# A change to a kernel

A Trainium2 kernel in Tile. Each change is traced through the code before it is run; then its result is given, and at the end why.

## The inputs

From the reference program:

~~~python
D_MODEL = 1024
BATCH = 1
SEQ = 512
DEPTH = 2
N_MIXERS = 2
N_RWKV_LAYERS = (DEPTH + 1) // 2
N_GMLP_LAYERS = DEPTH // 2
N_MEM = 256
RWKV_HEAD = 64
RWKV_HEADS = D_MODEL // RWKV_HEAD
LORA_DECAY = 64
LORA_AAA = 64
LORA_GATE = 160
GN_EPS = 64e-5
GMLP_CHUNK = 128
GMLP_WIDTH = 2 * D_MODEL
GMLP_GROUP_DIM = 128
GMLP_GROUPS = GMLP_WIDTH // GMLP_GROUP_DIM
XATTN_HEADS = 4
XATTN_HEAD_DIM = D_MODEL // XATTN_HEADS
D_FF = 2816
RMS_EPS = 1e-6
kernel_name = "rwkv7_gmlp_interleaved_macaron_memxattn"
~~~

The reference program's inputs, by name, type and shape:

~~~text
x: float32 [1, 512, 1024]
mem: float32 [1, 256, 1024]
mem_norm: float32 [1024]
mem_w_kv: float32 [1024, 2048]
ffn1_norm: float32 [2, 1024]
ffn1_w_in: float32 [2, 1024, 5632]
ffn1_w_out: float32 [2, 2816, 1024]
mix_norm: float32 [2, 1024]
xattn_norm: float32 [2, 1024]
xattn_wq: float32 [2, 1024, 1024]
xattn_wo: float32 [2, 1024, 1024]
ffn2_norm: float32 [2, 1024]
ffn2_w_in: float32 [2, 1024, 5632]
ffn2_w_out: float32 [2, 2816, 1024]
rwkv_mu: float32 [1, 6, 1024]
rwkv_w_rkv: float32 [1, 1024, 3072]
rwkv_w0: float32 [1, 1024]
rwkv_w1: float32 [1, 1024, 64]
rwkv_w2: float32 [1, 64, 1024]
rwkv_a0: float32 [1, 1024]
rwkv_a1: float32 [1, 1024, 64]
rwkv_a2: float32 [1, 64, 1024]
rwkv_g1: float32 [1, 1024, 160]
rwkv_g2: float32 [1, 160, 1024]
rwkv_k_k: float32 [1, 1024]
rwkv_k_a: float32 [1, 1024]
rwkv_r_k: float32 [1, 16, 64]
rwkv_ln_w: float32 [1, 1024]
rwkv_ln_b: float32 [1, 1024]
rwkv_w_o: float32 [1, 1024, 1024]
gmlp_w_uv: float32 [1, 1024, 4096]
gmlp_v_norm: float32 [1, 2048]
gmlp_w_s: float32 [1, 16, 128, 128]
gmlp_b_s: float32 [1, 16, 128]
gmlp_w_o: float32 [1, 2048, 1024]
final_norm: float32 [1024]
~~~

## The kernel

This version passes the check below. Parts that the changes do not touch are left out, as marked.

~~~python
import math
from contextlib import ExitStack
import numpy as np
import concourse.bass as bass
import concourse.tile as tile
from concourse import mybir
F32 = mybir.dt.float32
F32R = mybir.dt.float32r
AF = mybir.ActivationFunctionType
ALU = mybir.AluOpType
PSUM = bass.MemoryType.PSUM
DRAM = bass.MemoryType.DRAM
P = 128
C = 1024
T = 512
NT = T // P
KC = C // P
NF = 22
NMEM = 256
N_L1 = KC * 288
# ... lines 21 to 23 left out
RMS_EPS = 1e-6
# ... lines 25 to 30 left out
FFN_GROUPS = (range(0, 6), range(6, 14), range(14, 22))
class Trunk:
    def __init__(self, ctx, tc, ins, out, plan):
        self.tc, self.nc, self.ins, self.out = tc, tc.nc, ins, out
        self.ctx = ctx
        self.plan = plan
        self.defer, self.after, self.done = [], [], []
        nc = self.nc
        self.const = ctx.enter_context(tc.tile_pool(name="const", bufs=1))
        self.dram = ctx.enter_context(tc.tile_pool(name="dram", bufs=1, space=DRAM))
        self.small = ctx.enter_context(tc.tile_pool(name="small", bufs=2))
        self.con = self.const.tile([P, NCON], F32, name="con")
        self.cols = self.const.tile([P, NCOL, KC], F32, name="cols")
        self.mhalf = self.const.tile([P, 32], F32, name="mhalf")
        nc.gpsimd.memset(self.mhalf, -0.5)
        self.ident = self.con[:, I_ID : I_ID + P]
# ... lines 47 to 52 stand in the diff
        if side:
            kw["side"] = side
        if space:
            kw["space"] = space
        return stack.enter_context(self.tc.tile_pool(**kw))
    def open_w(self, stack, raw, split, side=None):
        self.wraw = self.pool(stack, "wraw", raw, side)
        self.wspl = self.pool(stack, "wspl", split, side)
    def open_main(self, stack):
        self.psp = self.pool(stack, "psp", 8, space=PSUM)
        self.ahp = self.pool(stack, "ahp", 2)
        self.xp = self.pool(stack, "xp", 1)
        self.t2 = self.pool(stack, "t2", 2)
        self.tA = self.pool(stack, "tA", 2)
        self.gp = self.pool(stack, "gp", 1)
        self.alp = self.pool(stack, "alp", 2)
    def psum(self):
        return self.psp.tile([P, 512], F32, tag="ps", name="ps")
    def act_tile(self, name):
        hi = self.ahp.tile([P, KC, T], F32R, tag="a_hi", name=name + "_hi")
        lo = self.alp.tile([P, KC, T], F32R, tag="a_lo", name=name + "_lo")
        return hi, lo
    def split(self, hi, lo, src, eng=None):
        r = [self.nc.scalar.copy(hi, src)]
        for i in range(0, hi.shape[-1], 512) if eng is self.nc.gpsimd else ():
            s = slice(i, i + 512)
            eng.tensor_tensor(lo[:, s], src[:, s], hi[:, s].bitcast(F32), ALU.subtract)
        if eng is not self.nc.gpsimd:
            r.append(self.nc.vector.tensor_tensor(lo, src, hi.bitcast(F32), ALU.subtract))
        return r
    def wload(self, src, n=1024, eng=None, pool=None):
        raw = (pool or self.wraw).tile([P, n], F32, tag="raw", name="wraw")
        self.nc.sync.dma_start(raw, src)
        hi = self.wspl.tile([P, n], F32R, tag="whi", name="whi")
        lo = self.wspl.tile([P, n], F32R, tag="wlo", name="wlo")
        with ExitStack() as st:
            for i in self.after:
# ... lines 90 to 100 stand in the diff
                ps[:, n0:n1],
                [q[:, k * P : (k + 1) * P] for q in w],
# ... lines 103 to 108 stand in the diff
        for nb in range(nbs):
            ps = [self.psum() for _ in range(nt)]
            st = stag if nb == nbs - 1 else nch if lead and nb == 0 else 0
            def step(t, ch, w):
                for a in range(2):
                    k = 2 * ch + a
                    self.mm3(
                        ps[t],
                        [q[:, k, t * P : (t + 1) * P] for q in act],
                        [q[:, a * 512 : (a + 1) * 512] for q in w],
                        k == 0,
                        k == nk - 1,
                    )
            for ch in range(nch - st):
                before.get((nb, ch), lambda: None)()
                w = self.wload(src(nb, ch))
                for t in range(nt):
                    step(t, ch, w)
            ws = [self.wload(src(nb, ch)) for ch in range(nch - st, nch)] if nb or not early else early
            if first and nb == 0:
                first()
            for t in range(nt):
                for i, w in enumerate(ws):
                    step(t, nch - st + i, w)
                if self.defer and st and (nb or t >= lead - 1 or not lead):
                    self.flush(1)
                evac(t, nb, ps[t])
    def bcast_row(self, pool, row, n, tag):
        t = pool.tile([P, n], F32, tag=tag, name=tag)
        self.nc.scalar.dma_start(t, row.partition_broadcast(P))
        return t
    def sumsq(self, src, n, eps, prev=None):
        nc = self.nc
        for i in range(0, src.shape[-1], 512):
            junk = self.t2.tile([P, 512], F32, tag="t2b", name="junk")
            ss = self.small.tile([P, 1], F32, tag="ss", bufs=4, name="ss")
            nc.scalar.activation(junk, src[:, i : i + 512], AF.Square, accum_out=ss)
            ms = self.small.tile([P, 1], F32, tag="ms", bufs=8, name="ms")
            nc.vector.tensor_scalar(ms, ss, 1.0 / n, eps if prev is None else prev, ALU.mult, ALU.add)
            prev = ms
        return prev
    def rsqrt(self, ms):
        rs = self.small.tile([P, 1], F32, tag="rs", bufs=4, name="rs")
        self.nc.gpsimd.tensor_tensor(rs, ms, self.mhalf[:, 0:1], ALU.pow)
        return rs
    def rstd(self, src, n, eps):
        return self.rsqrt(self.sumsq(src, n, eps))
    def norm_t(self, src, gain, dst, ms=None, xn=None):
        nc = self.nc
        ms = self.sumsq(src, C, RMS_EPS) if ms is None else self.sumsq(src[:, 512:], C, RMS_EPS, ms)
        rs = self.rsqrt(ms)
        xn = self.tA.tile([P, 1024], F32, tag="xn", name="xn") if xn is None else xn
        for h in range(2):
            s = slice(h * 512, (h + 1) * 512)
            nc.vector.scalar_tensor_tensor(xn[:, s], src[:, s], rs, gain[:, s], ALU.mult, ALU.mult)
        def transposes():
            for h in range(2):
                ps = self.psum()
                for j in range(4):
                    k = 4 * h + j
# ... lines 169 to 179 stand in the diff
            self.nc.sync.dma_start(self.x[:, t, :], src[t])
    def begin(self, i):
        kind = self.plan[i][0]
        if kind == "final":
# ... lines 184 to 189 stand in the diff
            self.hT = self.r1.tile([P, KC, T + 1], F32, tag="h", name="hT")
            self.nc.gpsimd.memset(self.hT[:, :, 0:1], 0.0)
            self.pre = self.r1.tile([P, N_L1 + C], F32, tag="L", name="pre")
            with self.later(0):
# ... lines 194 to 199 stand in the diff
        src = self.x[:, t, :]
        if kind == "final":
            ms = self.sumsq(src, C, RMS_EPS) if ms is None else self.sumsq(src[:, 512:], C, RMS_EPS, ms)
            rs = self.rsqrt(ms)
            y = self.tA.tile([P, 1024], F32, tag="xn", name="y")
            for h in range(2):
                s = slice(h * 512, (h + 1) * 512)
                nc.vector.scalar_tensor_tensor(y[:, s], src[:, s], rs, self.gain[:, s], ALU.mult, ALU.mult)
                nc.sync.dma_start(self.out[t * P : (t + 1) * P, s], y[:, s])
            return lambda: None
        elif kind == "rwkv":
            nc.sync.dma_start(self.x_scr[t], src)
            def dst(h, ps):
# ... lines 213 to 219 stand in the diff
            if scale == 1.0:
                self.nc.vector.tensor_tensor(xs, ps, xs, ALU.add)
            else:
                self.nc.vector.scalar_tensor_tensor(xs, ps, scale, xs, ALU.mult, ALU.add)
            if final and nb == 0:
                if t == 0:
                    self.begin(nxt)
                mss[t] = self.sumsq(xs, C, RMS_EPS)
            if final and nb == 1:
                self.defer.append(self.norm_next(nxt, t, mss[t]))
        mss = {}
        return evac
    def later(self, i):
        return self.tc.issue_after(self.done[i].ins) if self.done else ExitStack()
    def flush(self, n=None):
        for _ in range(len(self.defer) if n is None else n):
            self.defer.pop(0)()
    def ffn(self, l, which, nxt):
        nc = self.nc
        w_in = self.ins[f"ffn{which}_w_in"][l]
        w_out = self.ins[f"ffn{which}_w_out"][l]
        nT = self.nT
        def finish(hT, j, pg, pu):
            s = self.t2.tile([P, T], F32, tag="t2a", name="silu")
            nc.scalar.activation(s, pg, AF.Silu)
            h = self.t2.tile([P, T], F32, tag="t2b", name="h")
            nc.vector.tensor_tensor(h, pu, s, ALU.mult)
            self.done = self.split(hT[0][:, j, :], hT[1][:, j, :], h)
        for gi, fs in enumerate(FFN_GROUPS):
# ... lines 249 to 277 stand in the diff
                hT,
                lambda nb, ch: w_out[nb, c0 + ch],
                len(fs) // 2,
                self.add_x(0.5, last, nxt),
                stag=len(fs) // 2 if last else 0,
            )
# ... lines 284 to 293 stand in the diff
                nc.scalar.copy(o, ps)
                d = self.m_scr[h].rearrange("p (k t) -> p k t", k=4)
                nc.scalar.dma_start(d[:, :, t * P : (t + 1) * P], o)
            self.defer.append(self.norm_t(m, gain, dst, xn=m))
    def mem_load(self):
        mT = self.r1.tile([P, 2, KC, NMEM], F32R, tag="h", name="mT")
        for i in range(4):
            raw = self.wraw.tile([P, 512], F32, tag="raw", name="mraw")
            self.nc.sync.dma_start(raw, self.m_scr[i // 2][:, (i % 2) * 512 : (i % 2) * 512 + 512])
            self.split(*[mT[:, j, 2 * i : 2 * i + 2, :].rearrange("p k t -> p (k t)") for j in range(2)], raw)
        self.mT = mT[:, 0], mT[:, 1]
    def mem_k(self):
        nc = self.nc
        src = lambda i: self.ins["mem_w_k"][i // 2][:, (i % 2) * 512 : (i % 2) * 512 + 512]
        ws = [self.wload(src(i), 512, pool=self.fraw) for i in range(2)]
        for i in range(2 * KC):
            f, h = divmod(i, 2)
            w = ws.pop(0)
            if i + 2 < 2 * KC:
                ws.append(self.wload(src(i + 2), 512, pool=self.fraw))
            if h == 0:
                ps = self.psum()
            for k in range(4):
                self.mm3(
# ... lines 318 to 321 left out
                    4 * h + k == KC - 1,
# ... lines 323 to 325 left out
            if h == 1:
                o = self.mst.tile([P, NMEM], F32, tag="kst", name="kst")
                nc.scalar.copy(o, ps[:, :NMEM])
                nc.sync.dma_start(self.kv_scr[f // 2][:, (f % 2) * 256 : (f % 2) * 256 + 256], o)
    def mem_v(self):
        nc = self.nc
        src = lambda i: self.ins["mem_w_v"][i // 8, i % 8 // 2][:, (i % 2) * 512 : (i % 2) * 512 + 512]
        ws = [self.wload(src(i), 512, pool=self.fraw) for i in range(2)]
        for i in range(2 * KC):
            nb, k = divmod(i, KC)
            w = ws.pop(0)
            if i + 2 < 2 * KC:
                ws.append(self.wload(src(i + 2), 512, pool=self.fraw))
            if k == 0:
                ps = [self.psum() for _ in range(2)]
            for t in range(2):
                self.mm3(ps[t], [q[:, k, t * P : (t + 1) * P] for q in self.mT], w, k == 0, k == KC - 1)
                yield
            if k == KC - 1:
                for t in range(2):
                    for j in range(2):
                        o = self.mst.tile([P, 256], F32, tag="kst", name="vst")
                        nc.scalar.copy(o, ps[t][:, j * 256 : (j + 1) * 256])
                        nc.sync.dma_start(self.kv_scr[2 * nb + j][:, 512 + t * 256 : 768 + t * 256], o)
    def attn(self, l, nxt):
        nc = self.nc
        wq, wo = self.ins["xattn_wq"][l], self.ins["xattn_wo"][l]
        nT = self.nT
        qT = self.act_tile("qT")
        with ExitStack() as st:
            ptp = self.pool(st, "ptp", 2)
            smp = self.pool(st, "smp", 4)
            kvp = self.pool(st, "kvp", 3)
            ws = [self.wload(wq[f]) for f in range(2)]
            pq = [self.psum() for _ in range(2)]
            for half in range(2):
                for f in range(2):
                    self.gemm_a(pq[f], ws[f], nT, half * 256, half * 256 + 256)
                self.flush()
            for f in range(2):
                self.split(qT[0][:, f, :], qT[1][:, f, :], pq[f])
            oT = self.act_tile("oT")
            kv = {}
            def scores(h):
                raw = self.wraw.tile([P, 1024], F32, tag="raw", name="kvraw")
                nc.sync.dma_start(raw, self.kv_scr[h])
                kv[h] = [kvp.tile([P, 1024], F32R, tag=f"kv{i}", name=f"kv{i}") for i in range(2)]
                self.split(*kv[h], raw)
                out = []
                for tp in range(2):
                    ps = self.psum()
                    ps3 = ps.rearrange("p (t m) -> p t m", t=2)
                    for ti in range(2):
                        t = 2 * tp + ti
                        for j in range(2):
                            self.mm3(
# ... lines 382 to 390 left out
                    nc.vector.tensor_scalar(nm, mx, -1.0 / 16.0, None, ALU.mult)
# ... lines 392 to 404 left out
                    for ti in range(2):
                        nc.vector.tensor_scalar(p[:, ti, :], p[:, ti, :], rc[:, ti : ti + 1], None, ALU.mult)
                    out.append(p)
                return out
            def turned(p):
                ph = ptp.tile([P, 2, T], F32R, tag="ph", name="ph")
                pl = ptp.tile([P, 2, T], F32R, tag="pl", name="pl")
                for mc in range(2):
                    ps = self.psum()
# ... lines 414 to 417 left out
                    self.split(ph[:, mc, :], pl[:, mc, :], ps)
                return ph, pl
            def values(h, ph, pl):
                for dc in range(2):
                    ps = self.psum()
                    for mc in range(2):
                        o = 512 + mc * 256 + dc * P
                        self.mm3(
                            ps, [q[:, o : o + P] for q in kv[h]], [ph[:, mc, :], pl[:, mc, :]], mc == 0, mc == 1
                        )
                    self.split(oT[0][:, 2 * h + dc, :], oT[1][:, 2 * h + dc, :], ps)
            pend = {}
            def do(*steps):
                for what, h in steps:
                    if what == "s":
                        pend[h] = scores(h)
                    elif what == "t":
                        pend[h] = turned(pend[h])
                    else:
                        values(h, *pend.pop(h))
            s, t, v = [[(what, h) for h in range(4)] for what in "stv"]
            woven = {3: s[:1], 4: t[:1], 5: (s[1], v[0]), 6: t[1:2], 7: (s[2], v[1])}
            for f in range(2, KC):
                ps = self.psum()
                self.gemm_a(ps, self.wload(wq[f]), nT)
                self.split(qT[0][:, f, :], qT[1][:, f, :], ps)
                do(*woven.get(f, ()))
            self.gemm_b(
                oT,
                lambda nb, ch: wo[nb, ch],
# ... lines 448 to 453 stand in the diff
        nc = self.nc
        ins = self.ins
        nT = self.nT
        with ExitStack() as st:
            vp = self.pool(st, "vp", 1)
            v = vp.tile([P, NT, HID], F32, name="v")
            ws = vp.tile([P, 16, P], F32, name="ws")
            bs = vp.tile([P, 16, P], F32, name="bs")
            nc.scalar.dma_start(ws, ins["gmlp_w_sT"])
            nc.scalar.dma_start(bs.rearrange("p g t -> p (g t)"), ins["gmlp_b_s"].partition_broadcast(P))
            nc.gpsimd.affine_select(
                ws, ws, pattern=[[0, 16], [1, P]], compare_op=ALU.is_ge, fill=0.0, base=0, channel_multiplier=-1
            )
            def evac_v(t, nb, ps):
                nc.scalar.activation(v[:, t, nb * 512 : (nb + 1) * 512], ps, AF.Gelu_apprx_tanh)
                if nb == 3:
                    rs = self.rstd(v[:, t, :], HID, RMS_EPS)
                    nc.vector.tensor_scalar(v[:, t, :], v[:, t, :], rs, None, ALU.mult)
            self.gemm_b(nT, lambda nb, ch: ins["gmlp_w_v"][nb, ch], 4, evac_v, nbs=4, lead=2)
            for half in range(2):
                us = self.act_tile("us")
                for j in range(8):
                    g = 8 * half + j
                    pu = self.psum()
                    self.gemm_a(pu, self.wload(ins["gmlp_w_u"][g]), nT)
                    u = self.t2.tile([P, T], F32, tag="t2a", name="u")
                    nc.scalar.activation(u, pu, AF.Gelu_apprx_tanh)
                    pv = self.psum()
                    for t in range(NT):
                        nc.tensor.matmul(
                            pv[:, t * P : (t + 1) * P],
                            v[:, t, g * P : (g + 1) * P],
                            ws[:, g, :],
# ... lines 487 to 489 left out
                    m = self.t2.tile([P, NT, P], F32, tag="t2b", name="m")
                    vn = self.cols[:, VN + g // 8, g % 8 : g % 8 + 1]
                    nc.vector.scalar_tensor_tensor(
# ... lines 493 to 495 left out
                        bs[:, g : g + 1, :].to_broadcast([P, NT, P]),
                        ALU.mult,
                        ALU.add,
                    )
                    m2 = m.rearrange("p c t -> p (c t)")
                    nc.vector.tensor_tensor(m2, m2, u, ALU.mult)
                    self.split(us[0][:, j, :], us[1][:, j, :], m2)
                self.gemm_b(
                    us,
                    lambda nb, ch: ins["gmlp_w_o"][nb, 4 * half + ch],
                    4,
                    self.add_x(1.0, half == 1, nxt),
                    stag=4 if half == 1 else 0,
                )
    def rwkv(self, st):
        nc = self.nc
        arp = self.pool(st, "arp", 1)
        self.ARq = [p.tile([P, 4, NCH, P], F32, tag=f"AR{q}", name=f"AR{q}") for q, p in enumerate((self.r3, arp))]
        self.ivp = self.pool(st, "ivp", 1)
        r2 = self.pool(st, "r2", 1)
# ... lines 516 to 518 left out
        self.D = r2.tile([P, KC, NCH], F32, name="D")
        self.bon = r2.tile([P, NT, 16], F32, name="bon")
        self.sg = [r2.tile([P, T], F32R, name=f"sg{i}") for i in range(3)]
        scp = self.pool(st, "scp", 2, side="right", space=PSUM)
        self.sc = lambda: scp.tile([P, 512], F32, tag="sc", name="sc")
        self.open_w(st, 3, 3)
        self.ttp = None
        with ExitStack() as s2:
            self.rwkv_scan(s2)
    def rwkv_in(self, st, prologue):
        nc, ins = self.nc, self.ins
        col = lambda i, ct: self.cols[:, i, ct : ct + 1]
        hT = self.hT
        AR, BK = self.AR, self.BK
        self.psp = self.pool(st, "psr", 5, space=PSUM)
        acc = self.pool(st, "acc", 1, space=PSUM)
        sc = self.sc
        tmps = ExitStack()
        ep_ = self.pool(tmps, "ep_", 1)
        def tmp(tag, dt=F32):
            return ep_.tile([P, T + 1], dt, tag=tag, name=tag, bufs=1 + (tag[0] == "s"))
        first = tmp("fe"), tmp("em")
        tp = self.pool(tmps, "tp", 2)
        mm = nc.tensor.matmul
        act = nc.scalar.activation
        omu = self.const.tile([P, 6, KC], F32, name="omu")
        oka = self.const.tile([P, KC], F32, name="oka")
        nkk = self.const.tile([P, KC], F32, name="nkk")
        with self.later(1):
            nc.vector.tensor_scalar(omu, self.cols[:, 0:6, :], -1.0, 1.0, ALU.mult, ALU.add)
            nc.vector.tensor_scalar(oka, self.cols[:, KA, :], -1.0, 1.0, ALU.mult, ALU.add)
            nc.vector.tensor_scalar(nkk, self.cols[:, KK, :], -1.0, None, ALU.mult)
        c3 = lambda ap: ap.rearrange("p (c t) -> p c t", c=NCH)
        halves = (slice(0, 64), slice(64, 128))
        def xmix(m, ct):
            t1 = tp.tile([P, T], F32, tag="xm1", name="xm1")
            act(t1, hT[:, ct, 0:T], AF.Identity, scale=col(MU + m, ct))
            xm = tp.tile([P, T], F32, tag="xm2", name="xm2")
            nc.vector.scalar_tensor_tensor(
                xm, hT[:, ct, 1 : T + 1], omu[:, m, ct : ct + 1], t1, ALU.mult, ALU.add
# ... lines 559 to 564 left out
        xsp = self.pool(st, "xsp", 8, side="right")
        projs = ((2, 1), (0, 0), (3, 2))
        steps = [(p, nb, k) for p in range(3) for nb in range(2) for k in range(KC)]
        xs, ws = {}, {}
        def prepare(i):
# ... lines 570 to 574 left out
            src = ins["rwkv_w_rkv"][wi, nb, k // 2][:, (k % 2) * 512 : (k % 2) * 512 + 512]
            ws[i] = self.wload(src, 512, nc.gpsimd if late else nc.vector)
            if nb == 0:
                xm = xmix(m, k)
                xh = xsp.tile([P, 2, T], F32R, tag="xs", name="xs")
                nc.scalar.copy(xh[:, 0], xm)
                nc.gpsimd.tensor_tensor(xh[:, 1], xm, xh[:, 0].bitcast(F32), ALU.subtract)
# ... lines 582 to 584 left out
        def second_weights():
            for r, q, tags in zip(halves, halves[::-1], (("MD", "LT"), ("M2", "X"))):
                w2 = [ivp.tile([P, C], F32R, tag=tag, name=f"w2_{tag}") for tag in tags]
                for z in w2:
                    nc.gpsimd.memset(z[q].bitcast(F32), 0.0)
                for h in range(2):
                    hs = slice(512 * h, 512 * h + 512)
                    raw = self.wraw.tile([P, 512], F32, tag="raw", name="w2raw")
                    nc.scalar.dma_start(raw[r], ins["lora_2"][r, hs])
                    self.split(w2[0][r, hs], w2[1][r, hs], raw[r])
                w2s.append(w2)
        w1 = self.pre[:, :N_L1].rearrange("p (k m) -> p k m", k=KC)
        pwa, pg, pg2 = [self.psum() for _ in range(3)]
        twa = tmp("sq")[:, :T]
        tws = tmp("sh", F32R)[:, :T], tmp("sl", F32R)[:, :T]
        def turned(s):
            act(twa[halves[0], s], pwa[halves[0], s], AF.Tanh)
            nc.vector.tensor_copy(twa[halves[1], s], pwa[halves[1], s])
            self.split(*[z[:, s] for z in tws], twa[:, s])
        rooms = [z.rearrange("p k c j -> p (k c j)") for z in self.ARq[::-1]]
        def room(i):
            z, i = (first[i // 2], i % 2) if i < 4 else (rooms[i // 16 % 2], i % 16)
            return z[:, 256 * i : 256 * i + 256]
        for half in range(2):
            s = slice(256 * half, 256 * half + 256)
            for ct in range(KC):
# ... lines 611 to 614 left out
                with self.tc.high_priority(offset=60 if early else 0):
                    dx = room(n)
                    eng = nc.vector if early else nc.gpsimd
# ... lines 618 to 645 left out
        L = self.r1.tile([P, KC, T], F32, tag="L", name="L")
# ... lines 647 to 686 left out
        def post_k(nb):
            pn = acc.tile([P, 512], F32, tag="acc", name="pn")
            def part(i):
                ct = 4 * nb + i
                raw, a = AR[ct][:, :, 0:64], AR[ct][:, :, 64:128]
# ... lines 692 to 698 left out
                for par, rows in enumerate(halves):
                    ko = 64 - 64 * par
                    eng = nc.gpsimd if par else nc.vector
# ... lines 702 to 704 left out
            n1 = tmp("sq")[:, :T]
# ... lines 706 to 722 left out
            for i in range(4):
# ... lines 724 to 732 left out
                raw, a = AR[ct][:, :, 0:64], AR[ct][:, :, 64:128]
# ... lines 734 to 789 left out
                self.v = self.r1.tile([P, NT, C], F32, tag="L", name="v")
# ... lines 791 to 793 left out
        def products(i, fs=range(4)):
# ... lines 795 to 803 left out
        ps = []
# ... lines 805 to 832 left out
    def inverse(self, q):
# ... lines 834 to 836 left out
        rows = (slice(0, 64), slice(64, 128))
# ... lines 838 to 897 left out
        for r0 in (0, 64):
            r1 = r0 + 32
# ... lines 900 to 903 left out
        for step in range(2):
            for b in range(4):
                ps = sc().rearrange("p (h t) -> p h t", h=16)
                hs = slice(8 * b, 8 * b + 8)
                for h in range(8 * b, 8 * b + 8):
                    for r0 in (0, 64):
                        r1 = r0 + 32
# ... lines 911 to 915 left out
                for r0 in (0, 64):
                    r1 = r0 + 32
# ... lines 918 to 922 left out
    def rwkv_scan(self, st):
        nc, ins = self.nc, self.ins
        AR, BK, D = self.AR, self.BK, self.D
        sgh, sgl, sg2 = self.sg
        sc = self.sc
        rows = (slice(0, 64), slice(64, 128))
        mm = nc.tensor.matmul
        cof = lambda q: slice(4 * q, 4 * q + 4)
        def load_par(q):
# ... lines 932 to 936 left out
            raw = self.wraw.tile([P, 512], F32, tag="raw", name="g2raw")
            nc.scalar.dma_start(raw, ins["rwkv_g2"][0:P, hs])
            self.split(g2[:, 0], g2[:, 1], raw)
            raw = self.wraw.tile([P, 512], F32, tag="raw", name="g2raw")
# ... lines 941 to 1047 left out
        def new_set():
# ... lines 1049 to 1052 left out
            rz.append(cps[-1].tile([P, 2, 4, 64], F32, name="rz"))
# ... lines 1054 to 1068 left out
        def load_wo():
            hi, lo = [self.r3.tile([P, 4, 1024], F32R, tag=f"{z}0", name="wo_" + z) for z in ("AR", "BK")]
            self.wo = [(hi[:, ch], lo[:, ch]) for ch in range(4)]
            for i in range(8):
                hs = slice((i % 2) * 512, (i % 2) * 512 + 512)
                raw = self.wraw.tile([P, 512], F32, tag="raw", name="woraw")
# ... lines 1075 to 1086 left out
        py = None
        for n in range(2 * NCH):
# ... lines 1089 to 1106 left out
            for s in range(2):
                p1 = sm()
                for i in range(2):
                    for par in range(2):
                        k = 2 * s + i
                        mm(p1[rows[par], i, :], M[:, par, k, 0:64], SV[:, par, k, :], start=True, stop=True)
                e1 = cq.tile([P, 2, 64], F32, tag="e1", bufs=3, name="e1")
                if s:
                    nc.scalar.copy(e1, p1)
                else:
                    nc.vector.tensor_copy(e1, p1)
                es.append(e1)
# ... lines 1119 to 1122 left out
            for s in range(2):
                p2 = sm()
                for i in range(2):
                    for par in range(2):
                        r = rows[par]
                        mm(p2[r, i, :], tt[r, (2 * s + i) * NCH + c, :], es[s][r, i, :], start=True, stop=True)
                cs = slice(2 * s, 2 * s + 2)
                nc.vector.tensor_copy(AV[rows[0], 0, cs, :], p2[rows[0]])
                nc.scalar.copy(AV[rows[1], 1, cs, :], p2[rows[1]])
# ... lines 1132 to 1137 left out
            if not last:
                S1D = cq.tile([P, 4, 64], F32, tag="S0D", name="S0D")
                for s in range(2):
                    cs = slice(2 * s, 2 * s + 2)
                    p3 = sm()
                    for i in range(2):
                        for par in range(2):
                            k = 2 * s + i
                            mm(
                                p3[rows[par], i, :],
# ... lines 1148 to 1152 left out
                    for par in range(2):
                        r = rows[par]
                        dst = nx[0][r, par, cs, :]
                        if S0D is None:
                            nc.vector.tensor_copy(dst, p3[r])
                        else:
                            nc.vector.tensor_tensor(dst, p3[r], S0D[r, cs, :], ALU.add)
                if c + 2 < NCH:
                    for par in range(2):
                        r = rows[par]
                        nc.gpsimd.tensor_tensor(
                            S1D[r],
                            nx[0][r, par],
                            D[r, cof(q), c + 1 : c + 2].to_broadcast([64, 4, 64]),
                            ALU.mult,
# ... lines 1168 to 1173 left out
            if c % 2 == 0:
                gates.append(gate(c // 2, q, p4))
                py = yp.tile([P, 512], F32, tag="y", name="y")
            t0 = (c % 2) * 64
            for i in range(4):
                for par in range(2):
                    o = py[t0 : t0 + 64, (2 * i + par) * 64 : (2 * i + par) * 64 + 64]
                    mm(o, rz[n % 2][:, par, i, :], SV[:, par, i, :], start=True, stop=False)
                    mm(o, M[:, par, i, 64:128], AV[:, par, i, :], start=False, stop=True)
            if c % 2 == 1:
                side.append(epilogue(c // 2, q, py))
# ... lines 1185 to 1200 left out
    def rwkv_out(self, nxt):
        nc = self.nc
        yT = self.act_tile("yT")
        def turn(t):
            def go():
                for h in range(2):
                    ps = self.psum()
# ... lines 1208 to 1210 left out
                    sl = (slice(None), slice(4 * h, 4 * h + 4), slice(t * P, (t + 1) * P))
                    self.last = self.split(yT[0][sl], yT[1][sl], ps.rearrange("p (k t) -> p k t", k=4))
            return go
        self.defer = [turn(t) for t in range(NT)]
        src = lambda nb, ch: self.ins["rwkv_w_o"][nb, ch]
        self.flush(3)
        self.after = self.last
        self.gemm_b(
            yT,
            src,
# ... lines 1221 to 1224 left out
            first=lambda: self.load_x(self.x_scr),
            early=self.wo,
        )
    def run(self):
        plan = self.plan
        main, ws, right = ExitStack(), ExitStack(), ExitStack()
        if any(p[0] == "rwkv" for p in plan):
            self.r1 = self.pool(right, "r1", 1, "right")
        self.open_main(main)
        self.open_w(ws, 3, 5, "right")
        self.load_x(self.ins["x"].rearrange("(t p) c -> t p c", p=P))
        self.begin(0)
        self.nc.scalar.dma_start(self.con, self.ins["consts"])
        self.nc.sync.dma_start(self.cols, self.ins["cols"])
        for t in range(NT):
            z = self.norm_next(0, t)
            if t < 2:
                z()
            else:
                self.defer.append(z)
        for i, ph in enumerate(plan):
            kind = ph[0]
            if kind in ("ffn1", "ffn2"):
                self.ffn(ph[1], int(kind[3]), i + 1)
            elif kind == "attn":
                self.attn(ph[1], i + 1)
# ... lines 1251 to 1256 stand in the diff
                with ExitStack() as st:
                    self.rwkv(st)
                main, ws = ExitStack(), ExitStack()
                self.open_main(main)
                with ExitStack() as st:
                    self.open_w(st, 2, 3)
                    self.rwkv_out(i + 1)
# ... lines 1264 to 1269 stand in the diff
PLAN = [
    ("ffn1", 0),
    ("rwkv", 0),
    ("attn", 0),
    ("ffn2", 0),
    ("ffn1", 1),
    ("gmlp", 1),
    ("attn", 1),
    ("ffn2", 1),
    ("final",),
]
def _consts():
    p = np.arange(P)[:, None]
    c = np.zeros((P, NCON), np.float32)
    c[:, I_ID : I_ID + P] = np.eye(P)
# ... lines 1285 to 1291 left out
def _layout(a):
    a = {k: np.asarray(v) for k, v in a.items()}
    cc = np.ascontiguousarray
    def a_type(w):
        k, n = w.shape[-2] // P, w.shape[-1] // P
        w = w.reshape(*w.shape[:-2], k, P, n, P)
        d = w.ndim
        w = w.transpose(*range(d - 4), d - 2, d - 3, d - 4, d - 1)
        return cc(w.reshape(*w.shape[:-2], k * P))
    def b_type(w):
        k, n = w.shape[-2] // 256, w.shape[-1] // 512
        w = w.reshape(*w.shape[:-2], k, 2, P, n, 512)
        d = w.ndim
        w = w.transpose(*range(d - 5), d - 2, d - 5, d - 3, d - 4, d - 1)
        return cc(w.reshape(*w.shape[:-2], 1024))
    col = lambda v: v.reshape(-1, KC, P).transpose(2, 0, 1)
    o = {
# ... lines 1309 to 1311 left out
        "cols": cc(
            np.concatenate(
                [
                    col(a["rwkv_mu"][0]),
                    col(a["rwkv_w0"][0]),
                    col(a["rwkv_a0"][0]),
                    col(a["rwkv_k_k"][0]),
                    col(a["rwkv_k_a"][0]),
                    col(a["rwkv_r_k"][0].reshape(-1)),
                    col(a["gmlp_v_norm"][0]),
# ... lines 1322 to 1325 left out
        "mem_w_k": a_type(a["mem_w_kv"][:, :C]),
        "mem_w_v": b_type(a["mem_w_kv"][:, C:]),
        "rwkv_w_rkv": b_type(a["rwkv_w_rkv"][0].reshape(C, 3, C).transpose(1, 0, 2)),
        "lora_1": cc(
            np.concatenate([a["rwkv_w1"][0], a["rwkv_a1"][0], a["rwkv_g1"][0]], axis=1)
            .reshape(KC, P, 288)
            .transpose(1, 0, 2)
            .reshape(P, N_L1)
        ),
        "lora_2": np.concatenate([a["rwkv_w2"][0], a["rwkv_a2"][0]]),
        "rwkv_g2": a["rwkv_g2"][0],
        "rwkv_ln_w": a["rwkv_ln_w"][0],
        "rwkv_ln_b": a["rwkv_ln_b"][0],
        "rwkv_w_o": b_type(a["rwkv_w_o"][0]),
        "gmlp_w_u": a_type(a["gmlp_w_uv"][0][:, :HID]),
        "gmlp_w_v": b_type(a["gmlp_w_uv"][0][:, HID:]),
        "gmlp_w_sT": cc(a["gmlp_w_s"][0].transpose(2, 0, 1)),
        "gmlp_b_s": a["gmlp_b_s"][0].reshape(-1),
        "gmlp_w_o": b_type(a["gmlp_w_o"][0]),
        "xattn_wq": a_type(a["xattn_wq"]),
# ... lines 1346 to 1352 stand in the diff
        o[k] = a[k]
    return {k: cc(v) for k, v in o.items()}
def build(tc, ins, out, plan=PLAN):
    with ExitStack() as ctx:
        Trunk(ctx, tc, ins, out, plan).run()
def kernel(**inputs):
    import concourse.bacc as _bacc
    from concourse.bass_utils import run_bass_kernel_spmd as _run
    nc = _bacc.Bacc("TRN2", target_bir_lowering=False, num_devices=1)
    arrays, args = {}, {}
    for name, a in _layout(inputs).items():
        arrays[f"in_{name}_dram"] = a
        args[name] = nc.dram_tensor(
            f"in_{name}_dram", a.shape, mybir.dt.from_np(a.dtype), kind="ExternalInput"
        ).ap()
    out = nc.dram_tensor("out_0_dram", (T, C), F32, kind="ExternalOutput").ap()
# ... lines 1369 to 1371 left out
    return r.results[0]["out_0_dram"].reshape(1, T, C)
~~~

## The check

Each version is built for the chip and then run in the instruction-level simulator with its race detector on. The run must end, and the outputs must be finite and agree with the reference within bounds. A version can fail by a data race, a semaphore race, a deadlock, NaN or inf, wrong values, a read of memory that it has not written, or a refusal by the build. The simulator fills memory that was never written with NaN and refuses most reads of bytes that still belong to an earlier tile. Tile gives a tile its slot at its first write; tiles of one tag take their slots in the order in which the code first writes them, while other ready work may be reordered; a deadlock over slots is found when the kernel is built.

## Change 1, to the kernel above

~~~diff
--- before.py
+++ after.py
@@ -47,6 +47,7 @@
         self.kv_scr = [self.dram.tile([P, 1024], F32, name=f"kv_scr{h}") for h in range(4)]
         self.m_scr = self.dram.tile([2, P, 1024], F32, name="m_scr")
         self.mem_todo = True
+        self.fx = None
         self.x_scr = self.dram.tile([NT, P, C], F32, name="x_scr")
     def pool(self, stack, name, bufs, side=None, space=None):
         kw = dict(name=name, bufs=bufs, reuse_waits="tile")
@@ -90,11 +91,16 @@
                 st.enter_context(self.tc.issue_after(i.ins))
             self.split(hi, lo, raw, eng)
         return hi, lo
-    def mm3(self, ps, l, r, start, stop):
+    def mm3(self, ps, l, r, start, stop, **kw):
         mm = self.nc.tensor.matmul
-        mm(ps, l[0], r[0], start=start, stop=False)
-        mm(ps, l[0], r[1], start=False, stop=False)
-        mm(ps, l[1], r[0], start=False, stop=stop)
+        mm(ps, l[0], r[0], start=start, stop=False, **kw)
+        mm(ps, l[0], r[1], start=False, stop=False, **kw)
+        mm(ps, l[1], r[0], start=False, stop=stop, **kw)
+    def wtile(self, src, n=1024):
+        hi = self.wspl.tile([P, n], F32R, tag="whi", name="whi")
+        lo = self.wspl.tile([P, n], F32R, tag="wlo", name="wlo")
+        self.split(hi, lo, src)
+        return hi, lo
     def gemm_a(self, ps, w, act, n0=0, n1=T, nk=KC):
         for k in range(nk):
             self.mm3(
@@ -103,6 +109,15 @@
                 [q[:, k, n0:n1] for q in act],
                 k == 0,
                 k == nk - 1,
+            )
+    def gemm_h(self, ps, w, act, n0, n1):
+        for k in range(KC):
+            self.mm3(
+                ps[:, n0:n1],
+                [q[k // 4][:, k % 4 * P : k % 4 * P + P] for q in w],
+                [q[:, k, n0:n1] for q in act],
+                k == 0,
+                k == KC - 1,
             )
     def gemm_b(self, act, src, nch, evac, nt=NT, nbs=2, stag=0, lead=0, first=None, early=(), before={}):
         nk = 2 * nch
@@ -169,11 +184,159 @@
                     nc.tensor.transpose(ps[:, j * P : (j + 1) * P], xn[:, k * P : (k + 1) * P], self.ident)
                 dst(h, ps.rearrange("p (k t) -> p k t", k=4))
         return transposes
-    def norm_into(self, act, t, src, gain, ms=None):
+    def norm_into(self, act, t, src, gain, ms=None, keep=None):
         def dst(h, ps):
             sl = (slice(None), slice(4 * h, 4 * h + 4), slice(t * P, (t + 1) * P))
             self.split(act[0][sl], act[1][sl], ps)
+            if keep:
+                keep(t, h, ps)
         return self.norm_t(src, gain, dst, ms)
+    def open_sums(self, first):
+        if self.fx is None:
+            self.fx = ExitStack()
+            self.fxp = self.pool(self.fx, "fxp", 1)
+        big = self.r1 if first else self.fxp
+        b4 = [P, 4, 256]
+        z = big.tile([P, 8, 512], F32R, tag="h", name="s_hi")
+        self.s_hi = z[:, 0:6].rearrange("p (i a) (b t) -> p i (a b) t", i=3, b=2)
+        self.e_hl = z[:, 6], z[:, 7]
+        self.s_lo = big.tile([P, 3, 4, 256], F32R, tag="L", name="s_lo")
+        self.raw12 = [self.fxp.tile(b4, F32, tag=f"r{i}", name=f"r{i}") for i in range(2)]
+        self.todo = []
+    def close_sums(self):
+        if self.fx is not None:
+            self.fx.close()
+            self.fx = None
+    def keep(self, t, h, ps):
+        if t < 2:
+            self.nc.scalar.copy(self.raw12[h][:, :, t * P : (t + 1) * P], ps)
+            return
+        self.held = [ps] if h == 0 else self.held + [ps]
+        if h == 1:
+            self.todo.append((t, *self.held))
+    def block_sums(self):
+        nc = self.nc
+        v = nc.vector.tensor_tensor
+        sl = lambda t: slice((t - 2) * P, (t - 1) * P)
+        self.q3 = []
+        tm = lambda tag: self.t2.tile([P, 4, P], F32, tag=tag, name="sum")
+        for t, p21, p22 in self.todo:
+            r11, r12 = [r[:, :, sl(t)] for r in self.raw12]
+            r22, p7 = tm("t2a"), tm("t2b")
+            nc.scalar.copy(r22, p22)
+            v(r22, p21, r22, ALU.subtract)
+            v(p7, r11, p21, ALU.subtract)
+            self.split(self.s_hi[:, 0, :, sl(t)], self.s_lo[:, 0, :, sl(t)], r22)
+            v(r11, r22, r11, ALU.subtract)
+            self.split(self.s_hi[:, 1, :, sl(t)], self.s_lo[:, 1, :, sl(t)], r11)
+            self.split(self.s_hi[:, 2, :, sl(t)], self.s_lo[:, 2, :, sl(t)], p7)
+            v(r12, r12, r11, ALU.add)
+        self.todo = []
+    def last_sum(self):
+        for t in (2, 3):
+            s = slice(t * P, (t + 1) * P)
+            self.split(self.nT[0][:, 0:4, s], self.nT[1][:, 0:4, s], self.raw12[1][:, :, (t - 2) * P : (t - 1) * P])
+    def product(self, ps, w, col, act, start):
+        for k in range(4):
+            c = slice(col + k * P, col + (k + 1) * P)
+            self.mm3(
+                ps[:, :256],
+                [q[:, c] for q in w],
+                [q[:, k] for q in act],
+                start and k == 0,
+                k == 3,
+                skip_group_check=True,
+            )
+    def pair_load(self, row, odd):
+        nc = self.nc
+        G = self.wraw.tile([P, 1024], F32, tag="raw", name="g_raw")
+        E = self.fxp.tile([P, 512], F32, tag="er", bufs=2, name="e_raw")
+        T13 = (self.wraw if odd else self.fxp).tile([P, 1024], F32, tag="raw", name="t13_raw")
+        nc.sync.dma_start(G, row[:, 0:1024])
+        nc.sync.dma_start(
+            T13.rearrange("p (a n) -> p a n", a=2), row[:, 1536:2048].unsqueeze(1).to_broadcast([P, 2, 512])
+        )
+        nc.sync.dma_start(E, row[:, 1024:1536])
+        nc.gpsimd.dma_start(T13, row[:, 512:1536], accum_op=ALU.add)
+        return {"G": G, "E": E, "T": T13}
+    def pairs(self, rows, hT, j0, calls={}):
+        nc = self.nc
+        nT, sh, sl = self.nT, self.s_hi, self.s_lo
+        act = lambda k, t: [z[:, 4 * k : 4 * k + 4, 256 * t : 256 * t + 256] for z in nT]
+        sums = lambda i: [sh[:, i], sl[:, i]]
+        A11, A12, A22, Q3 = act(0, 0), act(1, 0), act(1, 1), act(0, 1)
+        Q5, P6, P7 = [sums(i) for i in range(3)]
+        v = nc.vector.tensor_tensor
+        n = len(rows)
+        W = {}
+        t0, t1 = slice(0, 256), slice(256, 512)
+        def load(p):
+            if p < n:
+                W[p] = self.pair_load(rows[p], p % 2)
+        def prep_g(p):
+            if p < n:
+                W[p]["g"] = self.wtile(W[p]["G"])
+        def prep_t24(p):
+            if p < n:
+                w = W[p]
+                G, E, T = w["G"], w["E"], w["T"]
+                v(G[:, 512:], T[:, :512], E, ALU.add)
+                v(G[:, :512], G[:, :512], G[:, 512:], ALU.add)
+                w["t24"] = self.wtile(G)
+        def prep_t13(p):
+            if p < n:
+                W[p]["t13"] = self.wtile(W[p]["T"])
+        def prep_e(p):
+            W[p]["e"] = self.e_hl
+            self.split(*self.e_hl, W[p]["E"])
+        def m1(p):
+            if p < n:
+                w = W[p]
+                w["a"] = self.psum()
+                w["s"] = self.t2.tile([P, T], F32, tag="t2b", name="s")
+                self.product(w["a"], w["g"], 512, A11, True)
+                nc.scalar.copy(w["s"][:, t1], w["a"][:, t0])
+        def tail(p):
+            if p < 0:
+                return
+            w = W.pop(p)
+            h, s = w["h"], w["s"]
+            self.product(w["c"], w["e"], 0, Q3, False)
+            v(h[:, t0], w["c"][:, t0], h[:, t0], ALU.subtract)
+            v(h, h, s, ALU.mult)
+            self.done = self.split(hT[0][:, j0 + p, :], hT[1][:, j0 + p, :], h)
+        load(0)
+        load(1)
+        prep_g(0)
+        prep_t24(0)
+        prep_t13(0)
+        m1(0)
+        for p in range(n):
+            w = W[p]
+            a, s = w["a"], w["s"]
+            b, c = self.psum(), self.psum()
+            w["c"] = c
+            h = w["h"] = self.t2.tile([P, T], F32, tag="t2a", name="h")
+            load(p + 2)
+            self.product(b, w["t24"], 512, P6, True)
+            v(h[:, t0], b[:, t0], s[:, t1], ALU.add)
+            prep_g(p + 1)
+            tail(p - 1)
+            self.product(c, w["t13"], 0, Q5, True)
+            self.product(b, w["t13"], 512, P7, False)
+            v(h[:, t1], b[:, t0], s[:, t1], ALU.add)
+            v(h[:, t1], c[:, t0], h[:, t1], ALU.subtract)
+            self.product(a, w["g"], 0, A12, False)
+            nc.scalar.activation(s[:, t0], a[:, t0], AF.Silu)
+            prep_e(p)
+            m1(p + 1)
+            prep_t24(p + 1)
+            self.product(b, w["t24"], 0, A22, False)
+            v(s[:, t1], b[:, t0], s[:, t1], ALU.add)
+            nc.scalar.activation(s[:, t1], s[:, t1], AF.Silu)
+            prep_t13(p + 1)
+            calls.get(p, lambda: None)()
+        tail(n - 1)
     def load_x(self, src):
         self.x = self.xp.tile([P, NT, C], F32, tag="x", name="x")
         for t in range(NT):
@@ -184,6 +347,8 @@
             self.gain = self.bcast_row(self.gp, self.ins["final_norm"], C, "gain")
             return
         l = self.plan[i][1]
+        if kind in ("rwkv", "gmlp", "attn"):
+            self.close_sums()
         name = {"ffn1": "ffn1_norm", "ffn2": "ffn2_norm", "attn": "xattn_norm"}.get(kind, "mix_norm")
         self.gain = self.bcast_row(self.gp, self.ins[name][l], C, "gain")
         if kind == "rwkv":
@@ -194,6 +359,8 @@
                 self.nc.scalar.dma_start(self.pre[:, :N_L1], self.ins["lora_1"])
         else:
             self.nT = self.act_tile("nT")
+            if kind in ("ffn1", "ffn2"):
+                self.open_sums(i == 0)
     def norm_next(self, i, t, ms=None):
         nc = self.nc
         kind = self.plan[i][0]
@@ -213,7 +380,7 @@
                 nc.scalar.copy(self.hT[:, 4 * h : 4 * h + 4, 1 + t * P : 1 + (t + 1) * P], ps)
             return self.norm_t(src, self.gain, dst, ms, self.pre[:, N_L1:])
         else:
-            return self.norm_into(self.nT, t, src, self.gain, ms)
+            return self.norm_into(self.nT, t, src, self.gain, ms, self.keep if kind != "attn" and kind != "gmlp" else None)
     def add_x(self, scale, final, nxt):
         def evac(t, nb, ps):
             xs = self.x[:, t, nb * 512 : (nb + 1) * 512]
@@ -249,29 +416,34 @@
             hT = self.act_tile("hT")
             fs = list(fs)
             j0 = 0
+            calls = {}
             if gi == 0:
                 j0 = 2
                 eng = nc.gpsimd if self.mem_todo else None
-                ws = [(self.wload(w_in[f], eng=eng), self.wload(w_in[NF + f], eng=eng)) for f in fs[:2]]
+                ws = []
+                for f in fs[:2]:
+                    g = self.wload(w_in[f][:, 0:1024], eng=eng)
+                    u = self.wload(w_in[f][:, 1024:2048], eng=eng)
+                    b = lambda z, i: z[:, 512 * i : 512 * i + 512]
+                    ws.append([[(b(z, 1), b(z, 0)) for z in g], [(b(z, 1), b(z, 0)) for z in u]])
                 ps = [(self.psum(), self.psum()) for _ in range(2)]
                 for half in range(2):
                     for j in range(2):
                         for q in range(2):
-                            self.gemm_a(ps[j][q], ws[j][q], nT, half * 256, half * 256 + 256)
+                            self.gemm_h(ps[j][q], ws[j][q], nT, half * 256, half * 256 + 256)
                     self.flush()
+                self.block_sums()
                 for j in range(2):
                     finish(hT, j, *ps[j])
-            for j in range(j0, len(fs)):
-                f = fs[j]
-                pg, pu = self.psum(), self.psum()
-                self.gemm_a(pg, self.wload(w_in[f]), nT)
-                self.gemm_a(pu, self.wload(w_in[NF + f]), nT)
-                finish(hT, j, pg, pu)
-                if gi == 0 and j == 3 and self.mem_todo:
-                    with self.later(0):
-                        self.mem_prep()
-                elif gi == 1 and j == 1:
-                    self.flush()
+                self.last_sum()
+                if self.mem_todo:
+                    def prep():
+                        with self.later(0):
+                            self.mem_prep()
+                    calls[1] = prep
+            elif gi == 1:
+                calls[1] = self.flush
+            self.pairs([w_in[f] for f in fs[j0:]], hT, j0, calls)
             last = gi == len(FFN_GROUPS) - 1
             c0 = fs[0] // 2
             self.gemm_b(
@@ -284,10 +456,9 @@
     def mem_prep(self):
         nc = self.nc
         self.mem_todo = False
-        gain = self.tA.tile([P, C], F32, tag="xn", name="mgain")
-        nc.scalar.dma_start(gain, self.ins["mem_norm"].partition_broadcast(P))
+        gain = self.bcast_row(self.gp, self.ins["mem_norm"], C, "gain")
         for t in range(2):
-            m = self.tA.tile([P, C], F32, tag="m", name="m")
+            m = self.tA.tile([P, C], F32, tag="xn", name="m")
             nc.scalar.dma_start(m, self.ins["mem"][t * P : (t + 1) * P, :])
             def dst(h, ps, t=t):
                 o = self.t2.tile([P, 4, P], F32, tag="t2a", name="mo")
@@ -448,6 +619,7 @@
                 4,
                 self.add_x(1.0, True, nxt),
                 stag=3,
+                first=st.close,
                 before={(0, 0): lambda: do(s[3], t[2]), (0, 1): lambda: do(v[2], t[3]), (0, 2): lambda: do(v[3])},
             )
     def gmlp(self, l, nxt):
@@ -1251,6 +1423,7 @@
             elif kind == "gmlp":
                 self.gmlp(ph[1], i + 1)
             elif kind == "rwkv":
+                self.close_sums()
                 ws.close()
                 main.close()
                 self.r3 = self.pool(right, "r3", 1, "right")
@@ -1264,6 +1437,7 @@
                 self.after = []
                 right.close()
                 self.open_w(ws, 3, 5, "right")
+        self.close_sums()
         main.close()
         ws.close()
         right.close()
@@ -1346,7 +1520,8 @@
         "xattn_wo": b_type(a["xattn_wo"]),
     }
     for k in ("ffn1", "ffn2"):
-        o[k + "_w_in"] = a_type(a[k + "_w_in"])
+        w = a_type(a[k + "_w_in"]).reshape(2, 2, NF, P, 2, 512)
+        o[k + "_w_in"] = cc(w[:, :, :, :, ::-1].transpose(0, 2, 3, 1, 4, 5).reshape(2, NF, P, 2048))
         o[k + "_w_out"] = b_type(a[k + "_w_out"])
         o[k + "_norm"] = a[k + "_norm"]
     for k in ("mem_norm", "mix_norm", "xattn_norm", "final_norm"):
~~~

### Trace

1. Hunks in order.
- `self.fx = None`: pool-stack handle.
- `mm3` takes `**kw`; new `wtile` (tags whi/wlo, no DMA); new `gemm_h` with half-split weights.
- `norm_into` takes `keep`. New `open_sums`/`close_sums` (pool fxp, tags h, L, r0, r1, er, raw; the first ffn uses r1's h and L), `keep`, `block_sums`, `last_sum`, `product`, `pair_load` (accumulating DMA) and `pairs`.
- `begin` closes and opens the sums; `norm_next` passes `keep`.
- `ffn`: first two f by `gemm_h`, the rest by `pairs`.
- `mem_prep`: gain moves to gp, m to tag xn.
- `attn`: `first=st.close`. `run`: two `close_sums`. `_layout`: w_in becomes [2, 22, 128, 2048].

2. Layout. `a_type` gives [2, 44, 128, 1024]. The reshape splits gate/up and the k halves, `::-1` swaps the k halves, and the transpose puts f first. A row is therefore [Wg1 | Wg0 | Wu1 | Wu0], where 0 means k tiles 0..3. In ffn, `b(z, 1)` is the k<4 half and `b(z, 0)` the other; `gemm_h` takes `q[k // 4]`. For k=5 it takes columns 128:256 of Wg1, as needed.

3. Activation sums. A11, A12 are tokens 0..255 with k halves 0, 1; A21, A22 are tokens 256..511. `keep` stores A11 and A12 in raw12 for t<2 and holds the PSUM tiles for t=2,3. `block_sums` forms Q5 = A21-A22, P6 = A21-A22-A11, P7 = A11-A21 (taken before r11 is overwritten), and r12 = A12+P6. `last_sum` puts r12 into nT[:, 0:4, 256:512], after both `gemm_h` halves have read it, and `act(0, 1)` is then Q3. Each vector operation has at most one PSUM input.

4. Weight sums. T13 starts as [Wu0|Wu0], and the accumulate adds `row[:, 512:1536]` = [Wg0|Wu1], giving [Wu0+Wg0 | Wu0+Wu1]. `prep_t24` makes G[512:] = Wg0+Wu0+Wu1 (T2), then G[:512] = Wg1+T2 (T4). `prep_g` has already split the original G, and Tile orders that read before the overwrite.

5. Algebra for one pair.
- a = A11·Wg0 = M1, saved in s[t1]; later + A12·Wg1, which is gate t0. Right.
- b = P6·T2; h[t0] = b+M1. Then b += P7·(Wu0+Wu1), h[t1] = b+M1, and h[t1] = c-h[t1] with c = Q5·(Wu0+Wg0).
- Expanding h[t1] by weight: Wu0 gets Q5-P6-P7 = A21. Wu1 gets -P6-P7 = A22. Wg0 gets Q5-P6-A11 = 0. That is up t1.
- gate t1 = b + A22·T4 + M1. Wg0: P6+A22+A11 = A21. Wg1: A22. Wu0: P6+P7+A22 = 0. Wu1: likewise 0.
- up t0 = c + Q3·Wu1 - (P6·T2+M1). Wu0: Q5-P6 = A11. Wu1: Q3-P6 = A12. Wg0: Q5-P6-A11 = 0.
All four blocks agree.

6. PSUM flags. The later products on a, b and c have start False. The Trainium skill's PSUM page says such a matmul adds where the written bit is set. The first product set those bits on columns 0:256, and each of a, b, c owns a bank, so no other first matmul clears them. Reads between products are ordered by Tile's same-bank dependencies. Each product ends with stop True, and all of them pass `skip_group_check=True`. Builder acceptance of that keyword is not printed.

7. Can the PSUM slots deadlock, with eight banks and held tiles? With a preceding `gemm_b`, t=2's transposes run before evac(3) and hold 2 banks. ffn writes 4, then `flush` writes t=3's 2: eight in all. `block_sums` needs no bank and frees four. In the very first ffn, 4 + 4 = 8. Inside pairs an iteration uses a(p), a(p+1), b(p), c(p), c(p-1), at most five at once. The transposes at calls[1] find room.

8. Raw slots. `load(0)`: G0 in wraw, T0 in fxp. `load(1)`: G1 and T1 in wraw, filling 3. `load(2)` in p=0 wants G0's slot, released by `prep_t24(0)` before the loop, and T0's, released by `prep_t13(0)`. `load(3)` in p=1 takes G1's and T1's, released in p=0. E2 waits for `prep_e(0)`, written later in the same iteration, but `prep_e(0)` needs nothing of E2, so no cycle. Last trips: `load(n)` and the prep calls on `p + 1` are guarded by `p < n`.

9. whi/wlo have five slots. Live at `prep_g(p+1)`: g, t24, t13 of p plus the new one, four. `prep_t24(p+1)` is the fifth; `prep_t13(p+1)` reuses t13(p) or g(p), both last read earlier in the iteration. Closes.

10. t2b has two slots. At `calls[1]` in group 0, s(1) and s(2) both live, and `mem_prep` first writes `junk`, tag t2b. Does that lock? junk waits for s(1), freed by `tail(1)` in p=2. `tail(1)` needs c(1), e(1), h(1) and s(1), all earlier; s(3) is first written after it and comes after junk in the tag's order. `later(0)` only makes mem work follow tail(0)'s copy. No path leads from tail(1) back to junk, so it is a delay, not a cycle. In group 1 `mo` uses t2a beside h(1); one slot is free and each mo leaves by DMA.

11. tag xn: the two m tiles hold both slots until group 1's flush. No other xn is requested in the rest of this ffn. gp's gain is overwritten only after ffn1's norms, which run before the deferred transposes; `begin` for rwkv rewrites it after m is normalised.

12. e_hl shares the tile with s_hi: rows 6 and 7, while the sums use 0:6. `tail(p-1)` precedes `prep_e(p)`, so the old e is consumed first.

13. r1's h and L: s_hi and s_lo are last read in group 2's pairs; hT and pre are first written in the later `gemm_b`. Where `mem_load` is called is not printed, but it reads m_scr, and its sole printed user of that tag, mT, is for memory work; no line puts it inside ffn.

14. Pool order. attn: `first` runs at nb=0, after all chunks and `before` steps, so `st.close()` precedes evac(0,0) and hence `begin` for ffn2, which opens fxp on a clean stack top. gmlp and rwkv close it in `begin`, after all pairs. "final" returns early, and `run` closes fx before main.

15. Space. Main and weights: ahp 32, alp 32, xp 16, t2 8, xn 8, gp 4, wraw 12, wspl 40 = 152 KiB. Later ffn: fxp 16+12+8+4+4 = 44, total 196. First ffn: r1 about 29.1 plus 16, about 197.1. gmlp, already passing, has 152+48 = 200 beside the same constants. Fits.

16. DMA legality. The accumulate is issued on gpsimd, which the Trainium skill's DMA page requires. It also asks that the earlier write's semaphore be awaited; both touch the same T13 tile, so Tile inserts that wait. The repeated element is only in the source.

17. Weighing: no fault was found. The riskiest new access is the accumulate into T13 after the broadcast load, closed by `nc.gpsimd.dma_start(T13, row[:, 512:1536], accum_op=ALU.add)` naming the same tile; next is junk's slot wait, closed by tail(1)'s independence. Residual doubt lies in builder acceptance and rounding growth. Forecast: a pass.

Verdict before the run: it passes the check (chance of passing: 84 in 100).

### Result

The version passed the check. It also gave the right result on a Trainium2 chip.

## Why change 1 passed

A near version was refused by the build:

~~~text
ValueError: Not enough space for pool "fxp" with 22 kb per partition, max_allocated=0 in MemoryType.SB. There was 19.59375 kb per partition left
  Pool allocated at kernel.py:58
  line 1546, in kernel: build(tc, args, out)
  line 1532, in build: with ExitStack() as ctx:
~~~

From that version to this one:

~~~diff
--- before.py
+++ after.py
@@ -198,8 +198,9 @@
         big = self.r1 if first else self.fxp
         b4 = [P, 4, 256]
-        z = big.tile([P, 4, 4, 256], F32R, tag="h", name="s_hi")
+        z = big.tile([P, 8, 512], F32R, tag="h", name="s_hi")
+        self.s_hi = z[:, 0:6].rearrange("p (i a) (b t) -> p i (a b) t", i=3, b=2)
+        self.e_hl = z[:, 6], z[:, 7]
         self.s_lo = big.tile([P, 3, 4, 256], F32R, tag="L", name="s_lo")
-        self.s_hi = z[:, 0:3]
-        self.raw12 = z[:, 3].bitcast(F32), self.fxp.tile(b4, F32, tag="r12", name="r12")
+        self.raw12 = [self.fxp.tile(b4, F32, tag=f"r{i}", name=f"r{i}") for i in range(2)]
         self.todo = []
     def close_sums(self):
@@ -287,13 +288,11 @@
                 W[p]["t13"] = self.wtile(W[p]["T"])
         def prep_e(p):
-            hi = self.fxp.tile([P, 512], F32R, tag="eh", name="e_hi")
-            lo = self.fxp.tile([P, 512], F32R, tag="el", name="e_lo")
-            self.split(hi, lo, W[p]["E"])
-            W[p]["e"] = hi, lo
+            W[p]["e"] = self.e_hl
+            self.split(*self.e_hl, W[p]["E"])
         def m1(p):
             if p < n:
                 w = W[p]
                 w["a"] = self.psum()
-                w["s"] = self.fxp.tile([P, T], F32, tag="s", bufs=3, name="s")
+                w["s"] = self.t2.tile([P, T], F32, tag="t2b", name="s")
                 self.product(w["a"], w["g"], 512, A11, True)
                 nc.scalar.copy(w["s"][:, t1], w["a"][:, t0])
~~~

The tightest place for `fxp` is SBUF during the first ffn, when `big` is `self.r1` and a separate `fxp` pool must fit beside all the others. There `fxp` holds tags r0, r1, er (two) and raw: 4 + 4 + 4 + 4 = 16 KiB.

The near version held r12 4, er 4, raw 4, eh 2, el 2 and s 6, exactly the refused 22 KiB. The message leaves 19.59375, so 16 fits with 3.59375 to spare if the rest is unchanged, as the shown diff suggests.

The difference comes from `W[p]["e"] = self.e_hl`, which puts E's split in rows 6 and 7 of the `s_hi` tile, and from `tag="t2b"`, which moves `s` into slots already counted. That saves 10 KiB; moving raw A11 out of `z` costs 4.

The sharing is sound: the sums use `z[:, 0:6]`, and `tail(p-1)` reads the old E before `prep_e(p)` rewrites it. `s` needs two slots, since `tail(p-1)` precedes `m1(p+1)`. The block algebra and the accumulating DMA on the same T13 tile also hold.

The trace in hindsight. The forecast was right. Steps 5, 8, 10, 12 and 15 carry it. Step 15 is false in "r1 about 29.1 plus 16, about 197.1": tag L is sized to its largest tile, `L` or `v`, 16384 bytes, and h to 16416, so r1 is 32800 bytes, about 32.03 KiB, and the sum about 200.03. That is just above the 200 of gmlp with which the step compared it, so its "Fits" did not follow from that comparison; the message's 19.59375 against 16 settles it. Step 6's doubt about `skip_group_check` and step 17's about rounding are settled by the pass and the chip run. Step 13 rested partly on the unprinted call of `mem_load`.

To carry over. When a change adds a pool beside one with shared tags, count each tag at its largest tile over the life of its pool, and add up the new pool with all the pools open beside it in the phase where together they take the most space. When scratch moves into an existing tile or tag, check that the old contents are read before each rewrite.
